# A change to a kernel

A Trainium2 kernel in raw Bass. Each change is traced through the code before it is run; then its result is given, and at the end why.

## The inputs

From the reference program:

~~~python
D_MODEL = 1024
BATCH = 1
SEQ = 256
DEPTH = 2
CHUNK = 64
N_MIXERS = 2
N_CONV_LAYERS = (DEPTH + 1) // 2
N_MLA_LAYERS = DEPTH // 2
D_FF = 2816
FFN_RES_WEIGHT = 0.5
CONV_WIDTH = 31
N_HEADS = 8
QK_NOPE = 128
QK_ROPE = 64
V_HEAD = 128
Q_LORA = 512
KV_LORA = 256
ROPE_THETA = 10000.0
Q_BLOCK = 128
RMS_EPS = 1e-6
POS_OFFSET_MAX = 65536
DEPTH_2 = 1
GRID_W = 64
CTX_LEN = 256
HG_HEADS = 4
HG_DK = 128
HG_DV = 128
HG_KEY = HG_HEADS * HG_DK
HG_VAL = HG_HEADS * HG_DV
HG_CHUNK = 64
ATT_HEADS = 8
ATT_KV_HEADS = 2
ATT_HEAD_DIM = 64
ATT_GROUPS = ATT_HEADS // ATT_KV_HEADS
ATT_Q = ATT_HEADS * ATT_HEAD_DIM
ATT_KV = ATT_KV_HEADS * ATT_HEAD_DIM
ROPE_AXIS_DIM = ATT_HEAD_DIM // 2
N_EXPERTS = 16
EC_CAPACITY_FACTOR = 2
EXPERT_FF = 1024
IN_SPLITS = (HG_KEY, HG_KEY, HG_KEY, HG_VAL, HG_VAL, ATT_Q, ATT_KV, ATT_KV, D_MODEL, D_MODEL)
IN_COLS = 3 * HG_KEY + 2 * HG_VAL + ATT_Q + 2 * ATT_KV + 2 * D_MODEL
N_MOD = 6
NORM_EPS = 1e-6
_drawn_inputs = setup_inputs
def setup_inputs(seed=0):
    out = dict(first_inputs(seed))
    for name, value in second_inputs(seed + 1).items():
        if name != "x":
            out[name + "_2"] = value
    return out
def setup_inputs(seed=0):
    import zlib
    import numpy as np
    out = dict(_drawn_inputs(seed))
    spreads = {}
    factors = {'ffn_norm1': 4.048,
     'mix_norm': 3.57,
     'ffn_norm2': 4.658,
     'conv_norm': 3.602,
     'mla_q_norm': 8.0,
     'mla_kv_norm': 8.0,
     'ctx_2': 4.542,
     'b_mod_2': 3.941,
     'norm2_g_2': 3.02,
     'hg_norm_g_2': 4.694,
     'q_norm_g_2': 8.0,
     'k_norm_g_2': 8.0}
    for name, (base, spread) in spreads.items():
        noise = np.random.default_rng([zlib.crc32(name.encode()), seed]).standard_normal(out[name].shape)
        drawn = base * np.exp(spread * noise) if base else spread * noise
        out[name] = __import__('jax').numpy.asarray(drawn.astype(out[name].dtype))
    for name, factor in factors.items():
        out[name] = (out[name] * factor).astype(out[name].dtype)
    return out
~~~

## The kernel

This version passes the check below. Parts that the changes do not touch are left out, as marked.

~~~python
from contextlib import ExitStack
import numpy as np
import concourse.bass as bass
from concourse import mybir
F32 = mybir.dt.float32
F32R = mybir.dt.float32r
I32 = mybir.dt.int32
U8 = mybir.dt.uint8
BF16 = mybir.dt.bfloat16
ALU = mybir.AluOpType
ACT = mybir.ActivationFunctionType
AX_X = mybir.AxisListType.X
P = 128
D = 1024
KD = D // P
T = 256
# ... lines 17 to 19 left out
SLOTS = 6
SLOT = 2048
# ... lines 22 to 24 left out
MLA_HEADS, NOPE, ROPE, VH = 8, 128, 64, 128
# ... lines 26 to 49 left out
PLACE = [n % SLOTS if n < FOUR_FROM else (n - FOUR_FROM) % 4 for n in range(FIRST["experts"])]
# ... lines 51 to 55 left out
HALF_ROOM = SLOT + 32
# ... lines 57 to 91 left out
ROWS_FIRST = 32
ROWS_A = {"ffn_norm1": 0, "mix_norm": 16, "ffn_norm2": 32, "conv_norm": 48, "mla_q_norm": 56, "mla_kv_norm": 60,
          "final_norm": 62}
N_ROWS_A = 70
ROWS_B = {"c_2": 0, "c_ctx_2": 8, "b_mod_2": 16, "norm1_g_2": 64, "norm2_g_2": 72, "hg_lb_logits_2": 80,
          "hg_norm_g_2": 96, "final_norm_g_2": 100}
N_ROWS_B = 108
CONST = {}
def constant_table():
    p = np.arange(P)
    parts = {
        "ident": np.eye(P),
        "ones": np.ones((P, T)),
        "headsum": (p[:, None] // ATT_HD == p[None, :] // ATT_HD),
    }
    quad = p[:, None] % 32 == np.arange(32)[None, :]
    def rotation(half):
        m = np.zeros((P, P))
        for col in range(P):
            if col % (2 * half) < half:
                m[col + half, col] = -1.0
            else:
                m[col - half, col] = 1.0
        return m
    parts["rope_rot"] = rotation(ROPE // 2)
    parts["axial_rot"] = rotation(ATT_HD // 4)
    rows = np.repeat(np.arange(T // 64, dtype=np.float32), 64)
    cols = np.tile(np.arange(64, dtype=np.float32), T // 64)
    axis_dim = ATT_HD // 2
    freq = (np.float64(10000.0) ** (-np.arange(0, axis_dim, 2) / axis_dim)).astype(np.float32)
    d = p % ATT_HD
    ang = np.where((d // axis_dim == 0)[:, None], rows[None, :], cols[None, :]).astype(np.float32)
    ang = (ang * freq[d % (axis_dim // 2)][:, None]).astype(np.float32)
    parts["axial_cos"] = np.cos(ang.astype(np.float64))
    parts["axial_sin"] = np.sin(ang.astype(np.float64))
    parts["iota"] = np.tile(np.arange(1, CAP + 1), (P, 1))
    parts["group_sum"] = (p[:, None] % 32 == np.arange(EXPERTS)[None, :])
    parts["cond_sel"] = (p[:, None] % 32 == np.arange(2)[None, :])
    parts["mask_rows"] = (p[:, None] == 0) & (p[None, :] < CHUNK)
    parts["mask_cols"] = np.tile(np.where(p < CHUNK, 0.0, MASKED), (P, 1))
    parts["quad"] = quad
    parts["inv_freq"] = (np.float64(10000.0) ** (-2.0 * (p % (ROPE // 2)) / ROPE))[:, None]
    at = 0
    for name, a in parts.items():
        CONST[name] = (at, at + a.shape[1])
        at += a.shape[1]
    return np.concatenate([np.asarray(a, np.float64).astype(np.float32) for a in parts.values()], axis=1)
def level_masks():
    s, t = np.arange(P)[:, None], np.arange(P)[None, :]
    m = [(s // (2 * h) == t // (2 * h)) & (s // h != t // h) for h in LEVELS] + [s == t]
    return np.ascontiguousarray(np.stack(m, axis=1).astype(np.int32))
CONSTANTS = constant_table()
MASKS = level_masks()
TWO_PI = 2.0 * np.pi
PI_A = 6.28125
PI_B = float(np.float32(np.round((TWO_PI - PI_A) * 2.0 ** 20) / 2.0 ** 20))
PI_C = float(np.float32(TWO_PI - PI_A - PI_B))
ROUND_MAGIC = 1.5 * 2.0 ** 23
PI_LIMIT = 3.1415925
def build(nc, x, positions, ffn_norm1, ffn1_w1, ffn1_w3, ffn1_w2, mix_norm, ffn_norm2, ffn2_w1, ffn2_w3, ffn2_w2,
          conv_w_pw1, conv_w_dw, conv_norm, conv_w_pw2, mla_w_a, mla_q_norm, mla_kv_norm, mla_w_uq, mla_w_ukv,
          mla_w_o, final_norm, c_2, ctx_2, c_ctx_2, w_mod_2, b_mod_2, norm1_g_2, norm2_g_2, w_in_2,
          hg_lb_logits_2, hg_norm_g_2, q_norm_g_2, k_norm_g_2, w_branch_a_2, w_branch_b_2, w_out_2, w_router_2,
          w_exp_gate_2, w_exp_up_2, w_exp_down_2, final_norm_g_2, constants, masks, out):
    vectors_a = {"ffn_norm1": ffn_norm1, "mix_norm": mix_norm, "ffn_norm2": ffn_norm2, "conv_norm": conv_norm,
                 "mla_q_norm": mla_q_norm, "mla_kv_norm": mla_kv_norm, "final_norm": final_norm}
    vectors_b = {"c_2": c_2, "c_ctx_2": c_ctx_2, "b_mod_2": b_mod_2, "norm1_g_2": norm1_g_2, "norm2_g_2": norm2_g_2,
                 "hg_lb_logits_2": hg_lb_logits_2, "hg_norm_g_2": hg_norm_g_2, "final_norm_g_2": final_norm_g_2}
    def as_rows(a):
        names = " ".join("abc"[:len(a.shape)])
        flat = a if len(a.shape) == 1 else a.rearrange(f"{names} -> ({names})")
        return flat.rearrange("(r f) -> r f", f=P)
    with ExitStack() as ctx:
        def sb(name, shape, dt=F32):
            return ctx.enter_context(nc.sbuf_tensor(name, shape, dt))
        sems = {}
        def sem(name):
            if name not in sems:
                sems[name] = ctx.enter_context(nc.semaphore(name))
            return sems[name]
# ... lines 172 to 182 stand in the diff
        roots = sb("roots", [P, 4 * T])
        std, rstd = roots[:, 0:2 * T], roots[:, 2 * T:4 * T]
        consts = sb("consts", [P, CONSTANTS.shape[1]])
        mask = sb("mask", [P, len(LEVELS) + 1, P], U8)
        vec_a = sb("vec_a", [P, N_ROWS_A])
        vec_b = sb("vec_b", [P, N_ROWS_B])
        qk_gain = sb("qk_gain", [P, 2])
        w_dw_room = sb("w_dw_room", [P, KD * 32])
        w_dw = w_dw_room[:, 0:2 * CONV_W].rearrange("p (k w) -> p k w", w=CONV_W)
        w_tap = w_dw_room[:, 64:256].rearrange("p (k g m) -> p k g m", g=4, m=8)
        cond_late = w_dw_room[:, :].rearrange("p (k c) -> p k c", c=32)
# ... lines 194 to 199 stand in the diff
        hidden = gated[:, 1, :].rearrange("p (a b t) -> p a b t", a=2, b=2)
        small = sb("small", [P, 64])
        router = sb("router", [P, KD, EXPERTS])
        pos_i = sb("pos_i", [P, T], I32)
        router_g = pos_i[:, :].bitcast(F32).rearrange("p (k e) -> p k e", e=32)
        neg_max, exp_sum, exp_rinv = small[:, 8:10], small[:, 10:12], small[:, 12:14]
        h_root, h_rinv = small[:, 24:26], small[:, 26:28]
        row_gain, eps_sq = small[:, 0:KD], small[:, 30:31]
        router_shift = small[:, 32:32 + EXPERTS]
        pair_gain = small[:, 48:64].rearrange("p (a k) -> p a k", a=2)
        route = std[:, 0:T]
        zero_w = sb("zero_w", [P, 512], BF16)
        eps_col = sb("eps_col", [P, 1])
        lb_tmp = sb("lb_tmp", [P, 3, 2, HG_HEADS])
# ... lines 214 to 220 stand in the diff
        SPLIT_ROOM = (HALF_BUFS - 1) * HALF_ROOM + SLOT
        LOW = ROWS_AT - HALF_BUFS * SLOT - 112
        HID_AT = ROWS_AT + 2 * KD * T
        def split_tensor(name, shape, first):
            return nc.alloc_sbuf_tensor_at(name, shape, F32R, offset=arena_at + 4 * first)
        w_split = split_tensor("w_split", [P, SPLIT_ROOM], LOW)
        x_split = split_tensor("x_split", [P, 2, KD, T], ROWS_AT)
        hid_split = split_tensor("hid_split", [P, 2, 2, 2, T], HID_AT)
        assert LOW + SPLIT_ROOM <= ROWS_AT and HID_AT + 8 * T <= ARENA
        def const(name, rows=P):
            a, b = CONST[name]
            return consts[0:rows, a:b]
        ident, ones = const("ident"), const("ones")
        class Region:
            def __init__(self):
                self.at = 0
            def take(self, *shape, rows=P):
                n = int(np.prod(shape))
                view = arena[0:rows, self.at:self.at + n]
                self.at += n
                assert self.at <= ARENA, self.at
                names = [f"d{i}" for i in range(len(shape))]
                if len(shape) > 1:
                    sizes = dict(zip(names, shape))
                    view = view.rearrange(f"p ({' '.join(names)}) -> p {' '.join(names)}", **sizes)
                return view
        r0 = Region()
        rows_a, rows_b, rows_dw = r0.take(P, rows=N_ROWS_A), r0.take(P, rows=N_ROWS_B), r0.take(D, rows=CONV_W)
        mask_in = r0.take(len(LEVELS) + 1, P).bitcast(I32)
        r1 = Region()
        PAD = CONV_W - 1
        WIDE = T + CONV_W - 3
        conv_in, glu_sig = r1.take(6, PAD + T + 1), r1.take(2, 2 * T)
        shifted_1, shifted_2 = r1.take(2, 4, WIDE), r1.take(2, 4, WIDE)
        cond_pad = r1.take(KD, 32)
        mod_rows = gated[:, 0, :].rearrange("p (r c) -> p r c", r=2)
        conv_acc = xn[:, :, T:2 * T]
        CONV_PLACE = (0, 1, 2, 1)
        def conv_pair(p):
            return conv_in[:, 2 * CONV_PLACE[p]:2 * CONV_PLACE[p] + 2, :]
        kept = nc.dram_tensor("kept", [3, 32, 2, 4, PAD + T + 1], F32).ap()
        x_room = arena[:, ROWS_AT:ROWS_AT + 2 * KD * T]
        shifted_3 = x_room[:, 0:8 * WIDE].rearrange("p (k g t) -> p k g t", k=2, g=4)
        shifted = {1: shifted_1, 2: shifted_2, 3: shifted_3}
        def tap_room(j):
            if j in (2, 3):
                room = arena[:, ARENA - 2048 + 1024 * (j - 2):ARENA - 2048 + 1024 * (j - 1)]
            elif j in (4, 5):
                return squares[:, 4 * (j - 4):4 * (j - 4) + 4, T:2 * T]
            else:
                room = x_room[:, 8 * WIDE:8 * WIDE + 1024] if j == 6 else gated[:, 1, :]
            return room.rearrange("p (g n) -> p g n", g=4)
# ... lines 273 to 280 stand in the diff
        mla_p, mla_pt = r2.take(3, 384), r2.take(2, 3, P)
        rope_k = r2.take(2, T)
        cos_t, sin_t, ang, turns, pos_f = (r2.take(T) for _ in range(5))
# ... lines 284 to 293 stand in the diff
            if (name, j) == ("mla_o", 1):
                return tail_r[:, :, :]
            if (name, j) in (("mla_a", 0), ("mla_a", 2), ("ukv", 1), ("mla_o", 2)):
                return squares_r[:, :, T:2 * T]
            return gated_r[:, 0:4, :] if (name, j) == ("mla_a", 3) else gated_r[:, :, :]
        def mla_place(name, j, tile):
            place = tile[:, PLACE[FIRST[name] + j], :]
            if name == "uq":
                return place[:, 0:1536].rearrange("p (k a c) -> p k a c", k=4, a=2)[:, :, :, 0:P]
            if (name, j) == ("mla_a", 3):
                if tile is ring_r:
                    return place[:, 512:1536].rearrange("p (k a c) -> p k a c", k=KD, a=2)
                return place[:, 0:512].rearrange("p (k c) -> p k c", c=ROPE).unsqueeze(2).to_broadcast([P, KD, 2, ROPE])
            return place.rearrange("p (k c) -> p k c", c=256)
        def mla_part(view, name, j, o):
            if name == "uq" or (name, j) == ("mla_a", 3):
                return view
            return view[:, 4 * o:4 * o + 4, :] if name == "ukv" else view[:, :, o * P:o * P + P]
        def mla_hi(name, j, o):
            hi = mla_room(name, j)
            if (name, j) == ("mla_a", 3):
                return hi.rearrange("p b (d a c) -> p (b d) a c", a=2, c=ROPE)
            return mla_part(hi.rearrange("p k (a c) -> p k a c", a=2) if name == "uq" else hi, name, j, o)
        r3 = Region()
        hg_q = r3.take(HG_HEADS, T)
        key_f, key_b = r3.take(HG_HEADS, 2 * T), r3.take(HG_HEADS, 2 * T)
        log_f, log_b = r3.take(HG_HEADS, 2 * T), r3.take(HG_HEADS, 2 * T)
        hg_v = r3.take(4, 512)
        att_q, att_k = r3.take(4, T), r3.take(ATT_KV, 2 * T)
        att_v = r3.take(4, P)
# ... lines 324 to 330 stand in the diff
        w_roots = nc.alloc_sbuf_tensor_at("w_roots", [P, KD, P], F32R, offset=roots_at)
        def w_hi(s):
            if s in (14, 16, 18, 20):
                return x_hi[:, :, 0:T]
            own = 0 if s < 12 and s % 2 == 1 or s == 13 else 1
            return w_gates[:, own, :].rearrange("p (k c) -> p k c", k=KD)
        def w_hi_half(s, o):
            if s == 19:
                return w_roots[:, :, :] if o == 0 else w_gates[:, 1, 1024:2048].rearrange("p (k c) -> p k c", k=KD)
            return w_hi(s)[:, :, o * P:o * P + P]
        def w_lo_half(s, o):
            return w_rest[:, PLACE[w_in_slot(s)], :, o * P:o * P + P]
        def w_in_half(s, o):
            return slot(w_in_slot(s)).rearrange("p (k c) -> p k c", k=KD)[:, :, o * P:o * P + P]
        HI_BEFORE = {14: 12, 15: 12, 16: 14, 17: 15, 18: 16, 19: 17, 20: 18}
        hg_gate = gated[:, 0, :].rearrange("p (a t) -> p a t", t=T)
        state0 = gated[:, 1, :].rearrange("p (d h v) -> p d h v", d=2, h=HG_HEADS)
        decay = squares[:, :, :].rearrange("p k t -> p (k t)").rearrange("p (r d h t) -> p r d h t", r=2, d=2, h=HG_HEADS)
        q_lvl = log_f.rearrange("p a t -> p (a t)").rearrange("p (r h t) -> p r h t", r=2, h=HG_HEADS)
        k_lvl = log_b.rearrange("p a t -> p (a t)").rearrange("p (r h t) -> p r h t", r=2, h=HG_HEADS)
        hg_p = tok[:, :, :].rearrange("p s (h t) -> p s h t", h=HG_HEADS)
        key_dec = xn[:, :, 0:T].rearrange("p (d h) t -> p d h t", d=2)
        key_dec_t = decay[:, 1].rearrange("p d h t -> p (d h t)").rearrange("p (d s c) -> p d s c", d=2, s=TT)
        q_dec = decay[:, 0]
        o_sq = decay[:, 1, 0]
        o_hg = decay[:, 1, 1]
        att_rot = q_lvl.rearrange("p r h t -> p (r h t)")
        att_sq = k_lvl.rearrange("p r h t -> p (r h t)")
        att_qr = key_f.rearrange("p a t -> p (a t)")[:, 0:4 * T].rearrange("p (a t) -> p a t", t=T)
        att_kr = key_f.rearrange("p a t -> p (a t)")[:, 4 * T:8 * T].rearrange("p (a t) -> p a t", t=2 * T)
        att_p = key_b.rearrange("p a t -> p (a t)")[:, 0:2048].rearrange("p (r h k) -> p r h k", r=2, h=2)
        att_pt = att_rot[:, 0:2048].rearrange("p (r h k q) -> p r h k q", r=2, h=2, k=4)
        mod_rows_end = key_b.rearrange("p a t -> p (a t)")[:, 0:1024].rearrange("p (r c) -> p r c", r=2)
        att_rinv = pre_c.rearrange("p d h t -> p (d h t)")[:, 0:2048]
        o_att = hg_q
        merged = xn[:, :, 0:T]
        h_sq = tok[:, :, :].rearrange("p s (a t) -> p (s a) t", t=T).rearrange("p (b a) t -> p b a t", a=2)
        def laid(view, *shape):
            names = [f"d{i}" for i in range(len(shape))]
            return view.rearrange(f"p ({' '.join(names)}) -> p {' '.join(names)}", **dict(zip(names, shape)))
        GROUP = 4
        x_exp = laid(arena[:, 0:KD * GROUP * CAP], KD, GROUP * CAP)
        gate_rows = arena[:, 17408:17920]
        aff, slot_tok = (laid(arena[:, a:a + TT * EXPERTS], TT, EXPERTS) for a in (22016, 22048))
        top8 = arena[:, 22080:22088]
        aff_e = laid(att_stat[:, 0:2, :].rearrange("p a b -> p (a b)"), TT, EXPERTS)
        choice = laid(roots[:, :], 4, T)
        gate_e, hid_e = choice[:, 0, :], choice[:, 1, :]
        y_e = choice[:, 2:4, :].rearrange("p a t -> p (a t)")
        work_a, work_b, chosen, slot_t = (choice[:, i, :] for i in range(4))
        spent = consts[:, CONST["headsum"][0]:CONST["axial_sin"][1]]
        picks = laid(spent[:, 0:TT * GROUP * CAP], TT, GROUP * CAP)
        spread_cur = spent[:, 256:512]
        hid_t = laid(spent[:, 512:768], KD, CAP)
        pick_cur = laid(spent[:, 768:832], TT, CAP)
        squares_flat = squares[:, :, :].rearrange("p k t -> p (k t)")
        xn_flat = xn[:, :, :].rearrange("p k t -> p (k t)")
        N_EXPERTS = FIRST["experts"]
        ring_flat = ring[:, :, :].rearrange("p s c -> p (s c)")
        pairs = [arena[:, a:a + 2 * SLOT] for a in (9216, 17920, 5120, 1024)] + [squares_flat] + \
                [ring_flat[:, a * SLOT:(a + 2) * SLOT] for a in (2, 4)] + [arena[:, 13312:13312 + 2 * SLOT]] + \
                [ring_flat[:, 0:2 * SLOT], xn_flat]
        apart = [gated[:, :, :].rearrange("p a c -> p (a c)"), h[:, :, :].rearrange("p k t -> p (k t)")]
        tiles = [pair[:, half * SLOT:half * SLOT + SLOT] for pair in pairs for half in range(2)] + apart
        TILES, LAST_TILE = len(tiles), 12 * EXPERTS - 1
        EARLY_TILES = TILES + 6
        GAIN_TILE = 12 * (EXPERTS - 1)
        gain_row = tiles[GAIN_TILE % TILES][:, 0:D]
        slot_full = [sem(f"slot_full_{i}") for i in range(SLOTS)]
        slot_free = sem("slot_free")
        half_done = sem("half_done")
        def wait_free(sp, n, more=0):
            if PRIOR[n] is not None:
                sp.wait_ge(slot_free, PRIOR[n] + 1 + more)
        def wait_full(pe, n, more=0):
            pe.wait_ge(slot_full[PLACE[n]], 16 * LOADS[n] + more)
        def wait_done(eng, n, more=0):
            if n in HALF:
                eng.wait_ge(half_done, HALF[n] + 2 + more)
            else:
                eng.wait_ge(slot_free, n + 1 + more)
        x_banks = banks(0, 4).rearrange("p (k t) -> p k t", t=T)
        def slot(n):
            return ring[:, PLACE[n], :]
# ... lines 415 to 445 left out
        def _(sp):
# ... lines 447 to 478 left out
            def ffn(f):
# ... lines 480 to 502 left out
                for c in range(first):
                    n = n0 + 2 + 3 * c
                    up(n, w1, c + 1, 0)
                    if n == SLOTS - 1:
# ... lines 507 to 574 left out
            def tile_load(i):
                src = exp_tiles[i % 12 // 2][i // 12][:, i % 2 * SLOT:i % 2 * SLOT + SLOT]
# ... lines 577 to 627 left out
        def _(pe):
# ... lines 629 to 642 left out
                pe.wait_ge(sem("x_split_ready"), X_BEFORE[name] + (pieces or X_PIECES[name]))
# ... lines 644 to 663 left out
                        pe.wait_ge(sem("squares_ready"), SQ_BEFORE[m] + i // per + 1)
# ... lines 665 to 763 left out
                    pe.wait_ge(sem("root_applied"), j // 2 - 1)
# ... lines 765 to 802 left out
            pe.wait_ge(sem("root_applied"), KD // 2)
# ... lines 804 to 814 left out
            pe.wait_ge(sem("squares_ready"), SQ_BEFORE["context"] + 1)
# ... lines 816 to 838 left out
            for j in range(3):
                hi, lo = mla_room("mla_a", j), mla_place("mla_a", j, ring_r)
                for o in range(2):
                    wait_part("mla_a", j, o)
                    c = slice(o * P, o * P + P)
                    for k in range(KD):
                        if j == 0 and o == 0 and k % 2 == 0:
                            wait_x("mla", k // 2 + 1)
                        for w, part in ((hi, 0), (hi, 1), (lo, 0)):
                            last = mm(ps[:, j, o * T:o * T + T], w[:, k, c], mla_x[:, part, k, :],
# ... lines 849 to 859 left out
            for k in range(KD):
                for w, part in ((hi, 0), (hi, 1), (lo, 0)):
                    last = mm(ps[:, 3, 0:T], w[:, k].rearrange("p a c -> p (a c)"), mla_x[:, part, k, :],
# ... lines 863 to 869 left out
            for j in range(4):
# ... lines 871 to 876 left out
                for o in range(2):
                    for k in range(4):
                        w = hi[:, k, o * P:o * P + P]
                        for i, (w, x) in enumerate(((w, lat_hi), (w, lat_lo), (lo[:, k, o, :], lat_hi))):
                            mm(ps[:, b, o * T:o * T + T], w, x[:, k, :], start=(k == 0 and i == 0), stop=(k == 3 and i == 2))
                for k in range(4):
                    for o in range(2):
                        c = k * 384 + 192 * o + NOPE
                        last = mm(ps[64 * o:64 * o + 64, b + 1, 0:T], slot(n)[:, c:c + ROPE], latent_n[:, k, :],
# ... lines 886 to 891 left out
            for j in range(2):
# ... lines 893 to 899 left out
                for o in range(4):
                    for k in range(2):
                        for i, (w, x) in enumerate(((hi, lat_hi), (hi, lat_lo), (lo, lat_hi))):
# ... lines 903 to 906 left out
                for t in range(TT):
                    for k in range(2):
                        for i, (w, x) in enumerate(((hi, lat_hi), (hi, lat_lo), (lo, lat_hi))):
# ... lines 910 to 914 left out
                    pe.wait_ge(sem("root_applied"), KD // 2 + 3)
# ... lines 916 to 947 left out
            def mla_product(j, o, first, end):
                wait_part("mla_o", j, o)
                hi, lo = mla_room("mla_o", j), mla_place("mla_o", j, ring_r)
                for k in range(first, end):
                    for i, (w, x) in enumerate(((hi, o_hi), (hi, o_lo), (lo, o_hi))):
                        last = mm(ps[:, j, o * T:o * T + T], w[:, k, o * P:o * P + P], x[:, k, :],
                                  start=(k == 0 and i == 0), stop=(k == MLA_HEADS - 1 and i == 2))
                return last
            for i in range(MLA_HEADS + 3):
                if i < MLA_HEADS:
# ... lines 958 to 962 left out
                if 2 <= i < MLA_HEADS + 2:
                    mla_turn(i - 2)
                if i == MLA_HEADS + 1:
                    pe.wait_ge(sem("mla_exp"), 2 * (MLA_HEADS - 1))
# ... lines 967 to 970 left out
            pe.wait_ge(sem("mla_out_taken"), MLA_HEADS)
            for j in range(4):
                for o in range(2):
                    last = mla_product(j, o, BEGUN if j == 0 and o == 0 else 0, MLA_HEADS)
# ... lines 975 to 994 left out
            def project(step):
# ... lines 996 to 1013 left out
                if name == "i":
                    wait_rest(s, 1)
                    lo = w_rest[:, PLACE[n], :, :]
                    for t in range(4):
                        for k in range(KD):
                            tokens = slice(t * P, t * P + P)
                            for part, (x_, w_) in enumerate(((x_hi, w_hi(s)), (x_hi, lo), (x_rest, w_hi(s)))):
# ... lines 1021 to 1027 left out
                for o in {"ak": (0,), "av": (1,)}.get(name, (0, 1)):
# ... lines 1029 to 1031 left out
                    for k in range(KD):
# ... lines 1033 to 1035 left out
                        mm(out_, hi, x_hi[:, k, rows], start=(k == 0), stop=False)
                        mm(out_, hi, x_rest[:, k, rows], start=False, stop=False)
                        last = mm(out_, lo, x_hi[:, k, rows], start=False, stop=(k == KD - 1))
# ... lines 1039 to 1211 left out
                pe.wait_ge(sem("squares_ready"), SQ_ALL + 4 + a)
# ... lines 1213 to 1268 left out
            def take(i):
                pe.wait_ge(tile_full(i), tile_count(i))
                return tiles[i % TILES]
            def expert(e):
                group, own = e // GROUP, slice((e % GROUP) * CAP, (e % GROUP) * CAP + CAP)
                final = e == EXPERTS - 1
                def product(m, j, src):
                    w = take(12 * e + 4 * m + j)
# ... lines 1277 to 1334 left out
        def _(act):
# ... lines 1336 to 1339 left out
                fn(squares[:, first:first + k_tiles, 0:n], src, ACT.Square).then_inc(sem("squares_ready"), 1)
# ... lines 1341 to 1365 left out
            def start_products(n0, gain, updates, norm, bank):
# ... lines 1367 to 1372 left out
                for k in range(KD):
# ... lines 1374 to 1383 left out
                    if k % 2 == 1:
                        ins.then_inc(sem("x_hi"), 1)
# ... lines 1386 to 1473 left out
            fn(squares[:, :, T:2 * T], ctx_rows, ACT.Square).then_inc(sem("squares_ready"), 1)
# ... lines 1475 to 1482 left out
            for g in range(4):
# ... lines 1484 to 1486 left out
                fn(x_g, x_g, ACT.Silu).then_inc(sem("x_hi"), 1)
# ... lines 1488 to 1498 left out
            def mla_weights(name, j, parts=(0, 1)):
# ... lines 1500 to 1504 left out
                for o in parts:
                    if o < MLA_PARTS[name, j]:
                        fn(mla_hi(name, j, o), mla_part(mla_place(name, j, ring), name, j, o), ACT.Copy
# ... lines 1508 to 1510 left out
            for k in range(KD):
                if k % 2 == 0:
                    act.wait_ge(sem("h_updated"), 4 * 3 + k // 2 + 1)
                ins = fn(mla_x[:, 0, k, :], h[:, k, :], ACT.Copy, scale=gains("mix_norm", 1)[:, k:k + 1])
                if k % 2 == 1:
                    ins.then_inc(sem("x_hi"), 1)
# ... lines 1517 to 1521 left out
            act.wait_ge(sem("root_applied"), KD // 2 + 1)
            square(latent[:, 0:4, :], 0, T)
# ... lines 1524 to 1527 left out
            fn(lat_hi[:, 0:4, :], latent_n[:, 0:4, :], ACT.Copy).then_inc(sem("x_hi"), 1)
            act.wait_ge(sem("root_applied"), KD // 2 + 2)
            square(latent[:, 4:6, :], 4, T)
# ... lines 1531 to 1533 left out
            fn(lat_hi[:, 4:6, :], latent_n[:, 4:6, :], ACT.Copy).then_inc(sem("x_hi"), 1)
# ... lines 1535 to 1574 left out
            for i in range(MLA_HEADS + 2):
                if i < MLA_HEADS:
# ... lines 1577 to 1584 left out
            act.wait_ge(sem("mla_out"), MLA_HEADS)
# ... lines 1586 to 1598 left out
            for g in range(4):
                act.wait_ge(sem("modulated"), SHIFTED["tokens"] + g + 1)
                fn(x_hi[:, 2 * g:2 * g + 2, T:2 * T], x_in[:, 2 * g:2 * g + 2, :], ACT.Copy).then_inc(sem("x_rounded"), 1)
            for g in range(2):
                fn(x_hi[:, 4 * g:4 * g + 4, 0:T], xn[:, 4 * g:4 * g + 4, 0:T], ACT.Copy).then_inc(sem("x_rounded"), 1)
# ... lines 1604 to 1720 left out
                fn(h_sq[:, piece, :, :], h[:, 2 * piece:2 * piece + 2, :], ACT.Square).then_inc(sem("squares_ready"), 1)
            for a in range(2):
                act.wait_ge(sem("h_updated"), 4 * 7 + a)
                fn(h_sq[:, 3, a, :], h[:, KD - 2 + a, :], ACT.Square).then_inc(sem("squares_ready"), 1)
# ... lines 1725 to 1778 left out
        def _(dve):
# ... lines 1780 to 1808 left out
            def x_lo(name):
                for g in range(4):
                    dve.wait_ge(sem("x_hi"), X_BEFORE[name] + g + 1)
                    hi, lo = (x_split[:, part, 2 * g:2 * g + 2, :] for part in range(2))
                    dve.tensor_tensor(lo, x_in[:, 2 * g:2 * g + 2, :], hi.bitcast(F32), ALU.subtract
                                      ).then_inc(sem("x_split_ready"), 1)
# ... lines 1815 to 1826 left out
            def update(factor, after, slots=None, f=None, los_last=False, rows=x_split):
                def lo(piece):
                    dve.wait_ge(sem("x_hi"), X_BEFORE[after[0]] + piece + 1)
# ... lines 1830 to 1832 left out
                    ins.then_inc(sem("x_split_ready"), 1)
# ... lines 1834 to 1849 left out
            def mla_weights(name, j, parts=(0, 1)):
                for o in parts[:MLA_PARTS[name, j]]:
                    dve.wait_ge(sem("w_hi_ready"), MLA_BEFORE[name, j] + o + 1)
                    dve.tensor_tensor(mla_part(mla_place(name, j, ring_r), name, j, o),
                                      mla_part(mla_place(name, j, ring), name, j, o), mla_hi(name, j, o).bitcast(F32),
# ... lines 1855 to 1859 left out
                dve.wait_ge(sem("squares_ready"), SQ_BEFORE[f"ffn{f}"] + 1)
# ... lines 1861 to 1908 left out
            for piece in range(4):
                if piece == 2:
                    split_lo(FIRST["ffn0"], 0)
                dve.wait_ge(sem("x_hi"), X_BEFORE["ffn0"] + piece + 1)
# ... lines 1913 to 1915 left out
                ins.then_inc(sem("x_split_ready"), 1)
# ... lines 1917 to 1947 left out
                                  ).then_inc(sem("root_applied"), 1)
            def glu(pair):
                dve.wait_ge(sem("root_applied"), pair + 1)
# ... lines 1951 to 2052 left out
            ffn(2, after_slot=FIRST["mla_a"], after=("mla", gains("mix_norm", 1)), rows=mla_x)
# ... lines 2054 to 2057 left out
            dve.wait_ge(sem("squares_ready"), SQ_BEFORE["mla"] + 1)
# ... lines 2059 to 2069 left out
                                  ).then_inc(sem("root_applied"), 1)
            def latent_rest(name, first, end):
                dve.wait_ge(sem("x_hi"), X_BEFORE[name] + 1)
                dve.tensor_tensor(lat_lo[:, first:end, :], latent_n[:, first:end, :], lat_hi[:, first:end, :].bitcast(F32),
                                  ALU.subtract).then_inc(sem("x_split_ready"), 1)
            r = ROWS_A["mla_q_norm"]
            scaled_rows(latent[:, 0:4, :], latent_ps[:, 0:4, :], 4, FIRST["mla_a"] + 1)
            mla_weights("mla_a", 3)
            mla_weights("uq", 0)
            dve.wait_ge(sem("root_applied"), KD // 2 + 1)
            normed("mla_q", latent_n[:, 0:4, :], latent[:, 0:4, :], vec_a[:, r:r + 4], region=T)
            scaled_rows(latent[:, 4:6, :], latent_ps[:, 4:6, :], 2, FIRST["mla_a"] + 2)
# ... lines 2082 to 2084 left out
            dve.wait_ge(sem("root_applied"), KD // 2 + 3)
            normed("mla_kv", latent_n[:, 4:6, :], latent[:, 4:6, :], vec_a[:, r + 4:r + 6])
# ... lines 2087 to 2141 left out
            def mla_take(hd):
                dve.wait_ge(sem("mla_out"), hd + 1)
                step(dve.tensor_copy(o_hi[:, hd, :], ps[:, 5 + hd % 2, 0:T]))
                settle()
                dve.tensor_tensor(o_lo[:, hd, :], ps[:, 5 + hd % 2, 0:T], o_hi[:, hd, :].bitcast(F32), ALU.subtract
                                  ).then_inc(sem("mla_out_taken"), 1)
            for i in range(MLA_HEADS + 3):
                if i < MLA_HEADS:
# ... lines 2150 to 2152 left out
                if 1 <= i <= MLA_HEADS:
# ... lines 2154 to 2172 left out
            def rest_x(piece, k, rows):
                dve.wait_ge(sem("x_rounded"), piece)
                dve.tensor_tensor(x_rest[:, k, rows], xn[:, k, rows], x_hi[:, k, rows].bitcast(F32), ALU.subtract
# ... lines 2176 to 2373 left out
                    dve.wait_ge(sem("squares_ready"), SQ_ALL + 2)
                    step(dve.tensor_tensor(h_sq[:, 0, :, :], h_sq[:, 0, :, :], h_sq[:, 1, :, :], ALU.add))
                    settle()
                    dve.wait_ge(sem("squares_ready"), SQ_ALL + 3)
# ... lines 2378 to 2467 left out
~~~

## The check

Each version is built for the chip and then run in the instruction-level simulator with its race detector on. The run must end, and the outputs must be finite and agree with the reference within bounds. A version can fail by a data race, a semaphore race, a deadlock, NaN or inf, wrong values, a read of memory that it has not written, or a refusal by the build. The simulator fills memory that was never written with NaN and refuses most reads of bytes that still belong to an earlier tile.

## Change 1, to the kernel above

~~~diff
--- before.py
+++ after.py
@@ -172,11 +172,18 @@
         ps = ctx.enter_context(nc.psum_tensor("banks", [P, 8, 512], F32))
         def banks(first, n):
             return ps[:, first:first + n, :].rearrange("p b c -> p (b c)")
+        def start_at(phase):
+            gap = (phase - -(-nc.sbuf_base // 32) * 32) % 128
+            if gap:
+                sb(f"gap_{nc.sbuf_base}", [P, gap // 4])
+        start_at(0)
         ring_at = -(-nc.sbuf_base // 32) * 32
-        ring = sb("ring", [P, SLOTS, SLOT])
+        ring_room = sb("ring", [P, SLOTS * SLOT + 16])
+        ring = ring_room[:, 0:SLOTS * SLOT].rearrange("p (s c) -> p s c", s=SLOTS)
         h = sb("h", [P, KD, T])
         xn_at = -(-nc.sbuf_base // 32) * 32
         xn = sb("xn", [P, KD, 2 * T])
+        start_at(0)
         squares_at = -(-nc.sbuf_base // 32) * 32
         squares = sb("squares", [P, KD, 2 * T])
         roots_at = -(-nc.sbuf_base // 32) * 32
@@ -194,6 +201,7 @@
         mod = sb("mod", [P, N_MOD * KD, 2])
         gain_mod = sb("gain_mod", [P, 4, KD])
         tok = sb("tok", [P, TT, D])
+        start_at(0)
         gated_at = -(-nc.sbuf_base // 32) * 32
         gated = sb("gated", [P, 2, 2 * 512])
         silu_gate = gated[:, 0, :].rearrange("p (a c) -> p a c", a=2)
@@ -214,7 +222,8 @@
         floor = sb("floor", [P, 2, 2, HG_HEADS])
         mla_stat = sb("mla_stat", [P, 4, MLA_HEADS, TT])
         att_stat = sb("att_stat", [P, 4, ATT_HEADS * TT])
-        ARENA = 22136
+        ARENA = 22088
+        start_at(0)
         arena_at = -(-nc.sbuf_base // 32) * 32
         arena = sb("arena", [P, ARENA])
         ROWS_AT = 15944
@@ -273,8 +282,11 @@
         PAIR_BANK = {1: 7, 2: 0, 3: 7}
         mod_rows_late = tok[:, 0, :].rearrange("p (r c) -> p r c", r=2)
         assert max(r0.at, r1.at) <= LOW
+        TAIL_AT = 20032
         r2 = Region()
-        latent, latent_n = r2.take(6, T), r2.take(6, T)
+        latent = r2.take(6, T)
+        r2.take(32)
+        latent_n = r2.take(6, T)
         q_nope, k_nope = r2.take(MLA_HEADS, T), r2.take(MLA_HEADS, T)
         rope_in, o_mla = r2.take(5, T), r2.take(MLA_HEADS, T)
         rope_a, rope_b, v_tok = r2.take(5, T), r2.take(5, T), r2.take(TT, MLA_HEADS, VH)
@@ -284,10 +296,10 @@
         ring_r = nc.alloc_sbuf_tensor_at("ring_r", [P, SLOTS, SLOT], F32R, offset=ring_at)
         squares_r = nc.alloc_sbuf_tensor_at("squares_r", [P, KD, 2 * T], F32R, offset=squares_at)
         gated_r = nc.alloc_sbuf_tensor_at("gated_r", [P, KD, 256], F32R, offset=gated_at)
-        tail_r = split_tensor("tail_r", [P, KD, 256], ARENA - 2048)
-        mla_x = split_tensor("mla_x", [P, 2, KD, T], 12 * T)
-        lat_lo, lat_hi = split_tensor("lat_lo", [P, 6, T], 0), split_tensor("lat_hi", [P, 6, T], 33 * T)
-        o_hi, o_lo = squares_r[:, :, 0:T], split_tensor("o_lo", [P, MLA_HEADS, T], 33 * T)
+        tail_r = split_tensor("tail_r", [P, KD, 256], TAIL_AT)
+        mla_x = split_tensor("mla_x", [P, 2, KD, T], 12 * T + 48)
+        lat_lo, lat_hi = split_tensor("lat_lo", [P, 6, T], 16), split_tensor("lat_hi", [P, 6, T], 33 * T + 48)
+        o_hi, o_lo = squares_r[:, :, 0:T], split_tensor("o_lo", [P, MLA_HEADS, T], 33 * T + 48)
         def mla_room(name, j):
             if name == "uq":
                 return tail_r[:, 4 * (j % 2):4 * (j % 2) + 4, :]
@@ -324,7 +336,7 @@
         gates_at = r3.at
         gate_a, gate_b = r3.take(KD, T), r3.take(KD, T)
         pre_x, pre_c = r3.take(2, HG_HEADS, T + 1), r3.take(2, HG_HEADS, T + 1)
-        x_hi = nc.alloc_sbuf_tensor_at("x_hi", [P, KD, 2 * T], F32R, offset=ring_at + 4 * 4 * SLOT)
+        x_hi = nc.alloc_sbuf_tensor_at("x_hi", [P, KD, 2 * T], F32R, offset=ring_at + 4 * (4 * SLOT + 16))
         x_rest = nc.alloc_sbuf_tensor_at("x_rest", [P, KD, 2 * T], F32R, offset=xn_at)
         w_rest = nc.alloc_sbuf_tensor_at("w_rest", [P, 4, KD, 256], F32R, offset=ring_at)
         w_gates = split_tensor("w_gates", [P, 2, SLOT], gates_at)
~~~

### Trace

1. The hunks in order.
 - `start_at(0)` pads `nc.sbuf_base` to a multiple of 128 bytes before `ring`, `squares`, `gated` and `arena`. `ring` becomes a view of `ring_room`, which has 16 more floats.
 - `ARENA` goes from 22136 to 22088, which moves `tap_room(2)` and `tap_room(3)`.
 - `TAIL_AT = 20032`. 32 floats go between `latent` and `latent_n`, so every later r2 buffer moves up 32.
 - `tail_r` moves to 20032, `mla_x` to 3120, `lat_lo` to 16, `lat_hi` and `o_lo` to 8496.
 - `x_hi` moves 16 floats up from slot 4. No semaphore, wait or PSUM bank changes.

2. Padding. The rounded base is a multiple of 32, so a gap is 0, 32, 64 or 96 bytes, giving 0 to 24 floats. A tensor is made only if it is nonzero, and its name carries the differing base. Four gaps add at most 384 bytes and the ring adds 64. The arena gives back 192. Growth is at most 256 bytes plus rounding. The full total cannot be formed from the printed lines.

3. Does the smaller arena still hold its fixed places? `HID_AT` = 15944 + 4096 = 20040, and 20040 + 2048 = 22088, equal to `ARENA`. `aff` is 22016..22048, `slot_tok` 22048..22080, `top8` 22080..22088. The pair at 17920 ends at 22016. All fit exactly. `LOW` and `SPLIT_ROOM` depend on unchanged numbers.

4. `tap_room(2)` is now 20040..21064 and `tap_room(3)` is 21064..22088. `x_room` ends at 20040, so they touch without overlap. Both coincide with `hid_split`, as they nearly did before. The waits that guard their first write are left out.

5. `x_hi` takes 4096 floats from 8208 to 12304. `ring_room` has 12288 + 16 = 12304, so the end is in bounds. `w_rest` covers 0..8192 and does not reach it. For its period `PLACE` uses `(n - FOUR_FROM) % 4`, slots 0 to 3, so slot loads do not meet it. The last 16 floats belong to nobody else.

6. The r2 layout is: `latent` 0..1536, spare 1536..1568, `latent_n` 1568..3104, `q_nope` 3104..5152, `k_nope` 5152..7200, `rope_in` 7200..8480, `o_mla` 8480..10528, `rope_a` 10528..11808, `rope_b` to 13088, `v_tok` to 15136, `mla_p` to 16288, `mla_pt` to 17056, `rope_k` to 17568, and the five tables to 18848. `tail_r` at 20032..22080 is clear of all of them. It overlaps the last 8 floats of `x_split`, whose reads in ffn2 feed the hidden values. `hid_split` was already under `tail_r`. The guarding waits are partly left out.

7. `mla_x` is 3120..7216. Does it meet `latent_n`, written while it may still be read? `latent_n` ends at 3104, so no. Its last 16 floats lie on `rope_in[:, 0, 0:16]`. PE reads them in the `mla_a` loops and the loop into `ps[:, 3, 0:T]`, all before the uq products. A rope result taken from a uq product therefore follows those reads, since the Trainium skill's tensor-engine page has MATMULs complete in program order. This closes for a write that waits on such a product.

8. `o_lo` is 8496..10544, 16 floats into `rope_a[:, 0, 0:16]`. Those floats are part of head 7, written by `mla_take(7)` after `dve.wait_ge(sem("mla_out"), 8)`. If row 0 of `rope_a` belongs to the first heads, their scores precede head 7's output on PE. The lines that read `rope_a` are left out. `lat_hi` is 8496..10032, inside `o_mla`.

9. `lat_lo` is [P, 6, T] from float 16, so it ends at 1552, inside the spare floats. As a whole it fits. It is not written as a whole, though: `latent_rest(name, first, end)` writes `lat_lo[:, first:end, :]`. For the query part, rows 0..4, that is floats 16..1040. `latent[:, 4:6, :]` is 1024..1536. The query residual now covers `latent[:, 4, 0:16]`, 16 tokens of the key-value latent. Before, rows 0..4 ended exactly at 1024.

10. Is that latent live at the time? DVE issues `normed("mla_q", ...)`, then directly `scaled_rows(latent[:, 4:6, :], ...)`. Later it waits `root_applied` at KD // 2 + 3 and issues `normed("mla_kv", latent_n[:, 4:6, :], latent[:, 4:6, :], ...)`. No `latent_rest` call lies between the first two, so the query residual is issued after the key-value latent is written. The call itself is in 2082 to 2084 or in 2087 onward, both left out. In the latter place every reader of `latent[:, 4:6]` has been issued, and the overlap is harmless if a wait also covers those reads. In the former the value is live.

11. What orders it against ACT in the former place? ACT issues `fn(lat_hi[:, 0:4, :], ...).then_inc(sem("x_hi"), 1)`, then waits `root_applied` at KD // 2 + 2, then issues `square(latent[:, 4:6, :], 4, T)`. `latent_rest` waits only `x_hi` at `X_BEFORE[name] + 1`, an increment that precedes the square in ACT's queue. So the DVE write to 1024..1040 and the ACT read of the same bytes have no printed edge between them. `normed("mla_kv")` would also read small residuals in place of the latent. The PE uq products need this residual through `x_split_ready`, which gives a reason to form it early, though the call's line is not visible.

12. The second call, rows 4..6, writes 1040..1552. It needs `lat_hi[:, 4:6]`, made from `latent_n[:, 4:6]`, hence after `normed("mla_kv")` has read `latent`. That one closes.

13. Weighing. The layout sums close, and the spills of `mla_x` and `o_lo` fall on rows with later or earlier lifetimes as far as printed. The one unclosed access is the query residual in `lat_lo`, 16 floats into the key-value latent, with ACT's square unordered against it if the hidden call stands before the key-value norm. The forecast is a data race met there, which would come ahead of the wrong values it would also cause. The left-out call position keeps a pass possible.

Verdict before the run: it fails with a data race (chance of passing: 42 in 100).

### Result

The version failed with a data race.

~~~text
RaceCondition: Single-core race (core 0)
WRITE(lat_lo_57) without proper synchronization with prior op READ(arena) which is Activation instruction #409, but this WRITE is only synchronized with Activation instructions through #408.
Prior Instruction I-9057 : ACT Activation wait:S[root_applied]>=6 out=[dt.float32@squares_set+2048:[[4096, 128], [512, 2], [1, 256]]] in=[dt.float32@arena_set+1024:[[22088, 128], [1, 512]], 0, 1, 0] func=ActivationFunctionType.Square  update:S[squares_ready]++1
Current Instruction I-10697 : DVE TensorTensor wait:S[x_hi]>=25 out=[dt.float32r@lat_lo_57_set:[[1536, 128], [1, 1024]]] in=[dt.float32@arena_set+1568:[[22088, 128], [1, 1024]], dt.float32@lat_hi_58_set:[[1536, 128], [1, 1024]]] op=AluOpType.subtract  update:S[x_split_ready]++1
~~~

## Trying a fix

Steps 9 to 11 found it: DVE #I-10697 writes `lat_lo` rows 0..3, floats 16..1040, against ACT #409, the Square reading 1024..1536, with only `x_hi` >= 25 between. `latent` must start at least 16 floats higher; moving the 32 spare floats ahead preserves all phases.

~~~diff
--- before.py
+++ after.py
@@ -285,6 +285,6 @@
         TAIL_AT = 20032
         r2 = Region()
+        r2.take(32)
         latent = r2.take(6, T)
-        r2.take(32)
         latent_n = r2.take(6, T)
         q_nope, k_nope = r2.take(MLA_HEADS, T), r2.take(MLA_HEADS, T)
~~~

`latent` becomes 32..1568, so its rows 4 and 5 start at 1056, past the query residual's end at 1040. `latent_n` and all later buffers stay at their places, and `lat_lo` ends at 1552, below 1568. The second residual, 1040..1552, follows the last reads of the key-value latent. The risk is a second fault that this race hid, in the spills of `mla_x` or `o_lo` or under `tail_r`, whose guards are partly left out. Chance of passing: 77 in 100.

The patched version passed the check.

The pass confirms that the check accepts the new place of `latent` (the patched version was not run on a chip). The patch cures the fault: the overlap of the query residual with the live rows is gone, no order is added and all of change 1's aims stay. "`latent` must start at least 16 floats higher" holds only while `lat_lo` stays at 16. The padding and the other moves were not tested singly.

## Why change 1 failed

Two accesses to shared bytes, one of them a write, need an order between engines, as the message demands. Before change 1 both buffers started at 0, so the query residual ended where row 4 began.

A chip would likely be harmed too (not run): the missing edge implies that the call precedes `normed("mla_kv", ...)`, which would read residuals. The Trainium skill's big-picture page says engines synchronise only through semaphores.

The trace in hindsight. The forecast was right. Step 9 decided it by testing the partial write `lat_lo[:, first:end, :]` rather than the whole buffer. Step 11 named the square and the `x_hi` wait that the message prints. Steps 10 and 11 rested on the left-out position of the query call, and the result bears out the place before the key-value norm. The second effect in step 11, `normed("mla_kv")` reading residuals, cannot arise in the patched version, where the rows no longer meet. The guarding waits left open in steps 4 and 6, and the readers of `rope_a` left open in step 8, are not all printed; the pass of the patched version shows only that the check accepts those placements.

To carry over. When one of two overlaid buffers is shifted, compare each partial write, row range by row range, with the live rows of the other; a shift of 16 floats can break an overlay whose row boundaries used to coincide, even though the whole buffer still fits its padding.
